# A change to a kernel

A Trainium2 kernel in Tile. Each change is traced through the code before it is run; then its result is given, and at the end why.

## The inputs

From the reference program:

~~~python
D_MODEL = 1024
BATCH = 1
SEQ = 512
DEPTH = 1
GLA_HEADS = 4
GLA_DK = 128
GLA_DV = 256
GLA_GATE_RANK = 16
GLA_GATE_NORM = 16.0
GLA_CHUNK = 64
SWA_HEADS = 16
SWA_KV_HEADS = 4
SWA_HEAD_DIM = 64
SWA_WINDOW = 128
SWA_BLOCK = 128
ROPE_THETA = 500000.0
ROPE_DIM = SWA_HEAD_DIM // 4
PEER_HEADS = 8
PEER_NKEYS = 128
PEER_EXPERTS = PEER_NKEYS * PEER_NKEYS
PEER_QDIM = 256
PEER_TOPK = 16
PEER_TOKEN_BLOCK = 128
NORM_EPS = 1e-6
GLA_KW = GLA_HEADS * GLA_DK
GLA_VW = GLA_HEADS * GLA_DV
SWA_QW = SWA_HEADS * SWA_HEAD_DIM
SWA_KVW = SWA_KV_HEADS * SWA_HEAD_DIM
IN_SPLITS = (GLA_KW, GLA_KW, GLA_VW, GLA_VW, GLA_GATE_RANK, SWA_QW, SWA_KVW, SWA_KVW, D_MODEL, D_MODEL)
IN_WIDTH = sum(IN_SPLITS)
IN_SPLIT_POINTS = tuple(int(v) for v in np.cumsum(IN_SPLITS)[:-1])
kernel_name = 'hybrid_gla_swa_sink_peer'
_drawn_inputs = setup_inputs
def setup_inputs(seed: int = 0) -> dict:
    key = jax.random.key(seed)
    ks = jax.random.split(key, 17)
    f32 = jnp.float32
    nrm = lambda k, shape, scale: jax.random.normal(k, shape, f32) * scale
    return {
        'x': nrm(ks[0], (BATCH, SEQ, D_MODEL), 1.0),
        'norm_mix_g': 1.0 + nrm(ks[1], (DEPTH, D_MODEL), 0.02),
        'w_in': nrm(ks[2], (DEPTH, D_MODEL, IN_WIDTH), D_MODEL ** -0.5),
        'w_gk2': nrm(ks[3], (DEPTH, GLA_GATE_RANK, GLA_KW), GLA_GATE_RANK ** -0.5),
        'b_gk': nrm(ks[4], (DEPTH, GLA_KW), 0.1),
        'gla_norm_g': 1.0 + nrm(ks[5], (DEPTH, GLA_DV), 0.02),
        'q_norm_g': 1.0 + nrm(ks[6], (DEPTH, SWA_HEAD_DIM), 0.02),
        'k_norm_g': 1.0 + nrm(ks[7], (DEPTH, SWA_HEAD_DIM), 0.02),
        'attn_sinks': nrm(ks[8], (DEPTH, SWA_HEADS), 0.1),
        'w_branch_a': nrm(ks[9], (DEPTH, GLA_VW, D_MODEL), GLA_VW ** -0.5),
        'w_branch_b': nrm(ks[10], (DEPTH, SWA_QW, D_MODEL), SWA_QW ** -0.5),
        'w_out': nrm(ks[11], (DEPTH, D_MODEL, D_MODEL), D_MODEL ** -0.5),
        'norm_ffn_g': 1.0 + nrm(ks[12], (DEPTH, D_MODEL), 0.02),
        'w_peer_q': nrm(ks[13], (DEPTH, D_MODEL, PEER_HEADS * PEER_QDIM), D_MODEL ** -0.5),
        'peer_sub_keys': nrm(ks[14], (DEPTH, PEER_HEADS, 2, PEER_NKEYS, PEER_QDIM // 2), (PEER_QDIM // 2) ** -0.5),
        'peer_u': nrm(ks[15], (DEPTH, PEER_EXPERTS, D_MODEL), D_MODEL ** -0.5),
        'peer_v': nrm(ks[16], (DEPTH, PEER_EXPERTS, D_MODEL), D_MODEL ** -0.5),
    }
def setup_inputs(seed=0):
    import zlib
    import numpy as np
    out = dict(_drawn_inputs(seed))
    spreads = {}
    factors = {'norm_mix_g': 3.965,
     'b_gk': 4.169,
     'gla_norm_g': 8.0,
     'q_norm_g': 8.0,
     'k_norm_g': 8.0,
     'attn_sinks': 8.0,
     'norm_ffn_g': 8.0,
     'w_peer_q': 3.943,
     'peer_sub_keys': 3.952,
     'peer_u': 4.374,
     'peer_v': 3.92}
    for name, (base, spread) in spreads.items():
        noise = np.random.default_rng([zlib.crc32(name.encode()), seed]).standard_normal(out[name].shape)
        drawn = base * np.exp(spread * noise) if base else spread * noise
        out[name] = __import__('jax').numpy.asarray(drawn.astype(out[name].dtype))
    for name, factor in factors.items():
        out[name] = (out[name] * factor).astype(out[name].dtype)
    return out
~~~

## The kernel

This version passes the check below. Parts that the changes do not touch are left out, as marked.

~~~python
from contextlib import ExitStack
import numpy as np
import concourse.bass as bass
import concourse.tile as tile
from concourse import mybir
from concourse._compat import with_exitstack
F32 = mybir.dt.float32
F32R = mybir.dt.float32r
BF = mybir.dt.bfloat16
I32 = mybir.dt.int32
U32 = mybir.dt.uint32
AF = mybir.ActivationFunctionType
OP = mybir.AluOpType
AX = mybir.AxisListType
PSUM = bass.MemoryType.PSUM
DRAM = bass.MemoryType.DRAM
D = 1024
T = 512
NT = 4
KB = 8
EPS = 1e-6
NEG = -1e30
SM = dict(gmix=(0, 8), gffn=(8, 16), glag=(16, 18), bgk=(18, 22), qg=(22, 86), kg=(86, 150),
          sink=(150, 166), cos=(166, 198), sin=(198, 230))
NSM = 230
WB = (2, 3)
NGA = 6
NXU = 6
XNB = {0: (0, 1, 2, 3), 1: (4, 5), 2: (6, 7)}
RS = (2, 2, 3, 4, 5, 5, 5, 6, 6, 7, 8, 9, 9, 9, 11, 11, 11, 11, 12, 12, 12, 14, 14, 14, 15, 16)
DVELO = 20
NWARM = 11
POOLLO = 6
DS = (1, 3, 5, 7, 9, 11, 13, 16)
LO = ((0, 2, 16, 0), (2, 2, 8, 32), (4, 4, 4, 48), (8, 8, 1, 64))
GH = [[f"gk{h}", f"gq{h}", f"gv{h}", f"gv{h}"] for h in range(4)]
UNITS = (["skv"] * 4 + ["glr"] + ["sq"] * 8 + ["gr"] * 8 + ["gb"] * 8
         + GH[0] + GH[1] + ["wb"] * WB[0] + GH[2] + ["wb"] * (WB[1] - WB[0]) + GH[3] + ["wb"] * (8 - WB[1])
# ... lines 39 to 52 stand in the diff
XG = 24
XR = 128 // XG
XS = -(-128 // XR)
XP_ = XG * XR
TG = 128 + XG
TB = 128 - XG
TD = T - TG
CT, CL = 32, 8
NGR = (TD - 128) // 4
NCT = (TD - 128 - CL) // CT
GA, GB = NCT * 4 * CT, (1 + 128 // CL) * 4 * CL
GO = GA + 4 * CL
assert NCT * CT + CL == TD - 128
CQ = CT // 4
PIECES = [(0, GA, 0, NCT * CT, CT), (GA, GA + GB, NCT * CT, TD, CL)] if CL < CT else [(0, GA + GB, 0, TD, CT)]
PHASES = [(0, N0), (N0, N0 + 20), (N0 + 20, NB)]
KEEP = N0 // 2 - NRP
VORD = [[*range(2 * KEEP, N0), *range(2 * KEEP)] if lo == 0 else [*range(lo, hi)] for lo, hi in PHASES]
QORD = [b // 4 for o in VORD for b in o[::4]]
DENSE = [(kind, b) for (lo, hi), o in zip(PHASES, VORD) for kind in "UV" for b in (range(lo, hi) if kind == "U" else o)]
assert KEEP % 2 == 0 and N0 % 4 == 0
@with_exitstack
def tile_block(ctx, tc, xT, wst, smalls, wgk2, keysT, uT, vv, uv_rows, out):
    nc = tc.nc
    ctx.enter_context(tc.manual_schedule())
    P = ctx.enter_context(tc.tile_pool(name="keep", bufs=1, side="left"))
    PS = ctx.enter_context(tc.tile_pool(name="psum", bufs=1, space=PSUM))
    sF = ctx.enter_context(ExitStack())
    F = sF.enter_context(tc.tile_pool(name="front", bufs=1, side="right"))
    xt = F.tile([128, KB, T], F32, name="xt", tag="gr")
    sm = P.tile([128, NSM], F32, name="sm")
    nc.sync.dma_start(sm, smalls)
    def S(n):
        return sm[:, SM[n][0]:SM[n][1]]
    ones = F.tile([128, 128], F32, name="ones")
    nc.vector.memset(ones, 1.0)
    eps = P.tile([128, 1], F32, name="eps")
    nc.vector.memset(eps, EPS)
    jp = F.tile([128, 128], I32, name="jp")
    nc.gpsimd.iota(jp, pattern=[[1, 128]], base=0, channel_multiplier=-1)
    ident = P.tile([128, 128], F32, name="ident")
    nc.vector.tensor_scalar(ident, jp, 0.0, None, op0=OP.is_equal)
    DR = ctx.enter_context(tc.tile_pool(name="scratch", bufs=1, space=DRAM))
    g3 = DR.tile([NB // 4 * 128 * 512, 1], F32, name="g3")
    zero = F.tile([128, 128], F32, name="zero")
    nc.gpsimd.memset(zero, 0.0)
    zq = [0]
    def zero_fill():
        if zq[0] < 16:
            nc.sync.dma_start(g3.rearrange("(n p a b) c -> n p a (b c)", n=16, p=128, b=128)[zq[0]],
                              zero[:, None, :].to_broadcast([128, 8, 128]))
            zq[0] += 1
    class Stream:
        def __init__(self, nraw, nsp, ahead):
            self.src, self.raw, self.hi, self.sp = [], {}, {}, {}
            self.nraw, self.nsp, self.ahead = nraw, nsp, ahead
            self.nd = self.nh = self.ns = 0
            self.lo_eng = lambda u: nc.gpsimd
            self.defer, self.goal, self.more = False, 0, 0
        def tile(self, tag, dt, u, n):
            k = u - len(UNITS)
            if k >= 0 and k % (n + 1) == n:
                return Dn.tile([128, 1024], dt, name=f"{tag}{u}", tag=tag + "x", bufs=1)
            return P.tile([128, 1024], dt, name=f"{tag}{u}", tag=tag, bufs=n)
        def dmas(self, n):
            while self.nd < min(n, len(self.src)):
                r = self.tile("raw", F32, self.nd, self.nraw)
                if self.nd:
                    nc.sync.dma_start(r, self.src[self.nd])
                self.raw[self.nd] = r
                self.nd += 1
        def first(self, u, j):
            if j == 0:
                self.hi[u] = self.tile("whi", F32R, u, self.nsp)
                self.sp[u] = (self.hi[u], P.tile([128, 1024], F32R, name=f"wlo{u}", tag="wlo", bufs=self.nsp))
                self.nh = self.ns = u + 1
            hi, lo = [x[:, j * 512:(j + 1) * 512] for x in self.sp[u]]
            r = self.raw[u][:, j * 512:(j + 1) * 512]
            nc.scalar.copy(hi, r)
            nc.vector.tensor_tensor(lo, r, hi.bitcast(F32), OP.subtract)
        def his(self, n):
            while self.nh < min(n, len(self.src)):
# ... lines 135 to 140 left out
        def splits(self, n):
            while self.ns < min(n, len(self.src)):
# ... lines 143 to 241 left out
    def x_norm():
# ... lines 243 to 257 left out
        for r, p, m in ((rt[:, 0], sst[:, 0:NT], rt[:, 1]), (rb, ssq, Bt[:, 1])):
            nc.scalar.activation(r, p, AF.Ln, bias=eps, scale=1.0 / D)
            nc.scalar.activation(r, r, AF.Exp, scale=-0.5)
            newton(r, p, 1.0 / D, m)
# ... lines 262 to 324 left out
        raw = sq[:, :, c * 512:(c + 1) * 512]
# ... lines 326 to 367 left out
    def fillers():
        while fill:
# ... lines 370 to 454 left out
    def step(n=1):
        for _ in range(n):
            while side:
# ... lines 458 to 462 left out
    def flush():
        while side:
            step()
    wait = [0]
    def tick():
        wait[0] -= 1
        while wait[0] <= 0 and side:
# ... lines 470 to 522 left out
    late, fill = [], []
    def gr_act(d):
        fill.append(lambda: nc.scalar.activation(gb[:, d], gr[:, d], AF.Tanh, scale=0.5))
        late.append(d)
    def gr_late():
        while fill:
            fill.pop(0)()
        while late:
            d = late.pop(0)
# ... lines 532 to 558 left out
    while fill:
# ... lines 560 to 774 left out
    xtok = XP.tile([128, D], F32, name="xtok")
    xtk2 = XP.tile([128, D], F32, name="xtk2", tag="xtk2")
    misc = XP.tile([128, 512], F32, name="misc")
    w3 = XP.tile([128, 128], F32, name="w3")
    x2d = DR.tile([XP_, D], F32, name="x2d")
    x1s = DR.tile([128, NT, D], F32, name="x1s")
    x1t = F.tile([128, NT, D], F32, name="x1t", tag="gb")
    sR = ctx.enter_context(ExitStack())
    RA = sR.enter_context(tc.tile_pool(name="work", bufs=1, side="left"))
    def slot(dt=F32, name="oo", n=1024):
# ... lines 785 to 819 left out
    nc.scalar.activation(rb, ssq, AF.Ln, bias=eps, scale=1.0 / D)
    nc.scalar.activation(rb, rb, AF.Exp, scale=-0.5)
    newton(rb, ssq, 1.0 / D, misc)
# ... lines 823 to 881 left out
    for hp in range(17):
# ... lines 883 to 903 left out
        if hp == NXU - 1:
# ... lines 905 to 908 left out
            Dn = ctx.enter_context(tc.tile_pool(name="dense", bufs=1, side="right"))
            R = sR.enter_context(tc.tile_pool(name="route", bufs=1, side="left"))
            idf = R.tile([128, NT, 2, 16, 8], BF, name="idf")
            idd = R.tile([128, NT, 16, 8], BF, name="idd")
            iof = R.tile([128, 128], F32, name="iof")
# ... lines 914 to 919 left out
        if hp == 9:
            c16 = R.tile([128, 16, 8], BF, name="c16")
            clo = R.tile([128, 16, 8], BF, name="clo")
# ... lines 923 to 938 left out
    pb = R.tile([128, 2, NT, 128], BF, name="pb")
# ... lines 940 to 954 left out
    def eq_mult(t, sd):
        eq = R.tile([128, 16, 128], BF, name="eq", tag="eq", bufs=1)
# ... lines 957 to 964 left out
    def decode(t):
        ij = R.tile([128, 2, 128], F32, name="ij", tag="ij", bufs=2)
# ... lines 967 to 979 left out
        eg = R.tile([128, 2, 128], F32, name="eg", tag="eg")
# ... lines 981 to 993 left out
        ijg = R.tile([128, 3, 128], F32, name="ijg", tag="ijg", bufs=2)
# ... lines 995 to 998 left out
    def place(ij):
        r4 = R.tile([128, 128], I32, name="r4")
        tk = R.tile([128, 4], I32, name="tk")
        nc.gpsimd.iota(tk[:, 0:1], pattern=[[0, 1]], base=0, channel_multiplier=1)
        nc.vector.tensor_scalar(tk[:, 1:2], tk[:, 0:1], 128 - CL, None, OP.bitwise_and)
        tf = R.tile([128, 4], F32, name="tf")
# ... lines 1005 to 1011 left out
        f = R.tile([128, 128], F32, name="pf")
# ... lines 1013 to 1064 left out
    def route():
# ... lines 1066 to 1074 left out
        mx = R.tile([128, 32], F32, name="gmax")
        nc.vector.tensor_copy(mx, b32[:, :, 0])
        nc.vector.tensor_tensor(b32, b32, mx[:, :, None].to_broadcast([128, 32, 16]), OP.subtract)
        nc.vector.tensor_copy(kh(pbf[:, 0]), posu.rearrange("p t h k -> p t k h"))
        pos_ = positions()
        next(pos_)
        dve[0] += 4.5
        yield
        next(pos_, None)
        dve[0] += 3.5
        yield
        d3 = decode(3)
        for i, c in enumerate((2.4, 0.9, 0.5, 2.7, 0.9, 0.5)):
            if i == 0:
                nc.scalar.activation(b32, b32, AF.Exp)
            next(d3)
            dve[0] += c
            yield
        ss = R.tile([128, 32], F32, name="gsum")
        nc.vector.tensor_reduce(ss, b32, AX.X, OP.add)
        nc.vector.reciprocal(ss, ss)
        nc.vector.tensor_tensor(b32, b32, ss[:, :, None].to_broadcast([128, 32, 16]), OP.mult)
        next(d3, None)
        dve[0] += 4.5
        scs.extend((h, k) for h in range(8) for k in range(16))
        yield
        d1 = decode(1)
        for c in (2.4, 0.9, 0.5, 2.7, 0.9, 0.5):
            next(d1)
            dve[0] += c
            yield
        next(d1)
        dve[0] += 0.8
        yield
        d0 = decode(0)
        for c in (2.4, 0.9, 0.5, 2.7, 0.9, 0.5):
            next(d0)
            dve[0] += c
            yield
        next(d0, None)
        dve[0] += 0.5
        next(d1, None)
        for i in range(AHEAD):
            onehot(i)
            dve[0] += 1.62
            yield
        dec = None
        for i in range(NGR):
            t = (TG + 4 * i) // 128 + 1
            k = i - (128 * (t - 1) - TG) // 4 if t > 2 else i
            if t < NT - 1 and k in DS:
                if k == DS[0]:
                    dec = decode(t)
                next(dec, None)
                dve[0] += 1.15
            if i + AHEAD < NGR:
                onehot(i + AHEAD)
                dve[0] += 1.62
            gmm(i)
            pe[0] += 0.896
            yield
    late, early, used, acc2 = [False], [0], [-1], []
    held, more = [False], []
    nxt, born, end, en = [], {}, [False], [0]
    sel = XP.tile([128, XG], F32, name="sel")
    nc.gpsimd.tensor_tensor(sel, ident[:, 0:XG], ident[:, XG:2 * XG], OP.add)
    for r in range(2, XR):
        nc.gpsimd.tensor_tensor(sel, sel, ident[:, r * XG:(r + 1) * XG], OP.add)
    nc.gpsimd.memset(misc[:, 384:384 + 2 * XS], 0.0)
    pend = []
    def gates():
        for h, w in pend:
            nc.scalar.activation(h, h, AF.Gelu)
            nc.scalar.activation(h, h, AF.Copy, scale=w)
        pend.clear()
    def gather():
        slots = [("v", s_) for s_ in range(128)] + [("y", s_) for s_ in range(XS)]
        n_ = len(slots)
        use = {"v": (128, hd, wgt, eidx), "y": (XP_, hd2, wgt2, eid2)}
        xs_ = {"v": xtok}
        acc = {"v": XP.tile([128, D], F32, name="accv", tag="xtk2")}
        nc.sync.dma_start(acc["v"], x1s[:, 0])
# ... lines 1157 to 1163 stand in the diff
                            pool_, tag, k_ = (P, "hlo", 1) if end[0] and en[0] % 3 == 0 else (Dn, "gbuf", 2)
                            en[0] += end[0]
# ... lines 1166 to 1172 stand in the diff
                        out=rows[n], out_offset=None, in_=uv_rows,
                        in_offset=bass.IndirectOffsetOnAxis(ap=ix[:, slots[n][1]:slots[n][1] + 1], axis=0))
                    n += 1
                    pool[0] += 1.5
                    born[n - 1] = max(pe[0], pool[0])
                    xfer(2.54)
        def product(k):
            if k == 112:
                xs_["y"] = Lt.tile([128, D], F32, name="xtk3")
                nc.sync.dma_start(xs_["y"][0:XP_, :], x2d)
            kind, s_ = slots[k]
            m, h_, w_, _ = use[kind]
            cur, hc = rows[k][0:m, 0:D], h_[0:m, s_:s_ + 1]
            nc.vector.scalar_tensor_tensor(cur, cur, 1.0, xs_[kind][0:m, :], OP.mult, OP.mult, accum_out=hc)
            pend.append((hc, w_[0:m, s_:s_ + 1]))
            if late[0]:
                gates()
            dve[0] += 1.22
            used[0] = k
        def addition(k):
            gates()
            kind, s_ = slots[k]
            m, h_, w_, _ = use[kind]
            cur = rows.pop(k)[0:m, D:]
            if kind == "y" and s_ == 0:
                acc["y"] = Lt.tile([128, D], F32, name="accy")
                nc.vector.tensor_scalar(acc["y"][0:m, :], cur, h_[0:m, 0:1], None, op0=OP.mult)
            else:
                a_ = acc[kind][0:m, :]
                nc.vector.scalar_tensor_tensor(a_, cur, h_[0:m, s_:s_ + 1], a_, OP.mult, OP.add)
            if kind == "v" and s_ == 127:
                nc.sync.dma_start(out[0:128, :], acc["v"])
            dve[0] += 1.31
            if k + 1 == early[0]:
                early[0] = 0
            issue(k + 1)
        issue(0)
        pu, pv = 0, 0
        more.append(lambda: issue(pv))
        nxt[:] = [0]
        yield
        while pv < n_:
            if pu < n_ and pu - pv < (2 if end[0] else 1):
                product(pu)
                pu += 1
            else:
                addition(pv)
                pv += 1
            nxt[:] = [pu] if pu == pv < n_ else []
            yield
        acc2.append(acc["y"])
    ring, gts, wrs, ws, accs = {}, {}, {}, {}, {}
    later, two = [], [None]
    def get(kind, b):
        assert DENSE[pos[0] - base] == (kind, b)
        pos[0] += 1
        xfer(1.27)
        return st.get(pos[0] - 1)
    def h_step(b, each=None):
        w = get("U", b)
        if LEAD <= b < N0 and b % 2 == 0:
            if b % 4 == 0 or two[0] is None:
                two[0] = PS.tile([128, 2, 512], F32, name="hp2", tag="S2")
            bank = two[0][:, b % 4 // 2]
        else:
            bank = PS.tile([128, 512], F32, name="hp", tag=f"M{(b // 2 if LEAD <= b < N0 else b) % 2}")
        ps = proj(w, XN, n=TD, c0=TG, bank=bank, each=each)
        p = b // 2
        spill = p < KEEP
        if b % 2 == 0:
            if spill:
                ring[p] = Dn.tile([128, 2, TD], F32, name="hw", tag="hw", bufs=2)
                Dn.tile([128, 8], F32, name="dpad", tag="dpad", bufs=1)
            else:
                ring[p] = Dn.tile([128, 2, TD], F32, name="ring", tag="ring", bufs=NRP)
        gates()
        nc.scalar.activation(ring[p][:, b % 2], ps[:, :TD], AF.Gelu)
        pe[0] += 24 * (TD / 2400 + 0.014)
        if spill and b % 2:
            nc.scalar.dma_start(hs[p], ring.pop(p).rearrange("p i t -> p (i t)"))
# ... lines 1253 to 1256 left out
    def h_load(p):
        if p < KEEP:
            ring[p] = Dn.tile([128, 2, TD], F32, name="ring", tag="ring", bufs=NRP)
# ... lines 1260 to 1311 left out
    def feed():
        due[0] += per[0]
        while due[0] >= 1:
# ... lines 1315 to 1319 left out
    def pump():
        for x in (dve, dma, pool):
            x[0] = max(x[0], pe[0] - SLACK)
        for _ in range(2):
            if side and (early[0] or not held[0]) and max(dve[0], dma[0], pool[0] - (0 if late[0] else POOLQ)) < pe[0] + SLACK:
                if nxt and not late[0] and pe[0] < born[nxt[0]] + LAND:
# ... lines 1326 to 1365 left out
    for ph, (b0, b1) in enumerate(PHASES):
        vo = VORD[ph]
        for b in range(b0, b1):
# ... lines 1369 to 1380 left out
            if b == N0 - TAIL - 6:
                late[0] = held[0] = True
            if b == N0 - TAIL - 1:
                while early[0]:
                    step()
                sR.close()
                Lt = ctx.enter_context(tc.tile_pool(name="late", bufs=1, side="right"))
                yT = Lt.tile([128, 8, TD], F32, name="yT")
            if b == N0 - GL:
                assert next(r_, 0) == 0
                while gout:
# ... lines 1392 to 1394 left out
                held[0] = False
# ... lines 1396 to 1405 left out
        while later:
# ... lines 1407 to 1411 left out
        end[0] = last
        for k in range(len(vo) - 2 if last else len(vo)):
# ... lines 1414 to 1422 left out
                w_b(vo[k + 2] // 2)
            v_step(b, k == 0, k == len(vo) - 1)
            if k == len(vo) - 1 and not last:
                sum_phase(ph)
            pump()
            if b == NB - 6:
                xr = P.tile([128, 4, D], F32, name="xr", tag="hhi")
                nc.sync.dma_start(xr[0:TB, 1], x1s[XG:, 1])
                nc.sync.dma_start(xr[0:XG, 0], x1s[0:XG, 1])
                nc.sync.dma_start(xr[:, 2:4], x1s[:, 2:4])
    wl_ = [get("V", NB - 2), get("V", NB - 1)]
    trs = []
    for c in range(7, -1, -1):
        for i in range(2):
            v_mm(c, NB - 2 + i, wl_[i], False, i == 1)
        trs.append(finish(c))
        if len(trs) > 2:
            trs.pop(0)()
        step(2)
    for f in trs:
        f()
    flush()
    for hf in range(2):
        ch = slice(hf * 512, (hf + 1) * 512)
        ps = PS.tile([128, 512], F32, name="xo", tag=f"M{1 - hf}")
        nc.tensor.matmul(ps[0:XG, :], sel[0:XP_, :], acc2[0][0:XP_, ch], start=True, stop=True)
        nc.vector.tensor_tensor(xr[0:XG, 0, ch], xr[0:XG, 0, ch], ps[0:XG, :], OP.add)
        nc.sync.dma_start(out[128:TG, ch], xr[0:XG, 0, ch])
def layout(inputs):
    f = np.float32
    A = {k: np.asarray(v) for k, v in inputs.items()}
    x = A["x"][0]
    win = A["w_in"][0]
    o = np.cumsum([0, 512, 512, 1024, 1024, 16, 1024, 256, 256, 1024, 1024])
    gq, gk, gv, gr, _, sq, sk, sv, ga, gb = [win[:, o[j]:o[j + 1]] for j in range(10)]
    heads = []
    for b in range(8):
        h = 8 * (b // 4) + b % 4
        heads += [h, h + 4]
    cols = np.concatenate([np.arange(h * 64, h * 64 + 64) for h in heads])
    sq = sq[:, cols]
    def ws(w):
        n = w.shape[1] // 128
        return w.reshape(8, 128, n, 128).transpose(2, 1, 0, 3).reshape(n, 128, 1024)
    def tm(w, kk):
        n = w.shape[1]
        return w.reshape(8 // kk, kk, 128, n).transpose(0, 2, 1, 3).reshape(8 // kk, 128, kk * n)
    parts = {"gr": ws(gr), "gb": ws(gb), "ga": ws(ga), "wa": ws(A["w_branch_a"][0]), "wb": ws(A["w_branch_b"][0][cols]),
             "wo": ws(A["w_out"][0]), "wpq": ws(A["w_peer_q"][0]), "glr": ws(win[:, o[4]:o[4] + 128]),
             "sq": np.concatenate([tm(sq[:, :512], 2), tm(sq[:, 512:], 2)]),
             "skv": tm(np.concatenate([sk, sv], 1), 2)}
    for h in range(4):
        parts[f"gk{h}"] = ws(gk[:, h * 128:h * 128 + 128])
        parts[f"gq{h}"] = ws(gq[:, h * 128:h * 128 + 128])
        parts[f"gv{h}"] = tm(gv[:, h * 256:h * 256 + 256], 4)
    n, wst = {}, []
    for u in UNITS:
        wst.append(parts[u][n.get(u, 0)])
        n[u] = n.get(u, 0) + 1
    inv = (f(500000.0) ** (-np.arange(0, 16, 2, dtype=f) / f(16))).astype(f)
    ang = np.arange(T, dtype=f)[:, None] * inv[None, :]
    col = lambda v: v.reshape(-1, 128).T
    row = lambda v: np.broadcast_to(v, (128, v.size))
    tab = lambda a: a.reshape(NT, 128, 8).transpose(1, 0, 2).reshape(128, 32)
    so = [8 * kvb + 4 * ab + hf * 2 + j for kvb in range(2) for hf in range(2) for ab in range(2) for j in range(2)]
    smalls = np.concatenate([col(A["norm_mix_g"][0]), col(A["norm_ffn_g"][0]), col(A["gla_norm_g"][0]),
                             col(A["b_gk"][0]), row(A["q_norm_g"][0]), row(A["k_norm_g"][0]),
                             row(A["attn_sinks"][0][so]), tab(np.cos(ang)), tab(np.sin(ang))], 1)
    U, V = A["peer_u"][0], A["peer_v"][0]
    C = np.ascontiguousarray
    return {
        "xT": C(x.T.reshape(8, 128, T).transpose(1, 0, 2)),
        "wst": C(np.stack(wst)),
        "smalls": C(smalls),
        "wgk2": C(A["w_gk2"][0]),
        "keysT": C(A["peer_sub_keys"][0].reshape(16, 128, 128).transpose(2, 0, 1)),
        "uT": C(U.reshape(128, 128, 8, 128).transpose(0, 3, 2, 1).reshape(128, 128, 1024)),
        "vv": C(V.reshape(128, 128, 1024)),
        "uv_rows": np.concatenate([U, V], 1),
    }
def kernel(**inputs):
    import concourse.bacc as _bacc
    from concourse.bass_utils import run_bass_kernel_spmd as _run
    nc = _bacc.Bacc("TRN2", target_bir_lowering=False, num_devices=1)
    arrays, args = {}, []
    for name, a in layout(inputs).items():
        arrays[f"in_{name}_dram"] = a
        args.append(nc.dram_tensor(f"in_{name}_dram", a.shape, mybir.dt.from_np(a.dtype), kind="ExternalInput").ap())
    args.append(nc.dram_tensor("out_0_dram", (T, D), F32, kind="ExternalOutput").ap())
    with tile.TileContext(nc) as tc:
        tile_block(tc, *args)
    r = _run(nc, [arrays], core_ids=[0])
    return r.results[0]["out_0_dram"].reshape(1, T, D)
~~~

## The check

Each version is built for the chip and then run in the instruction-level simulator with its race detector on. The run must end, and the outputs must be finite and agree with the reference within bounds. A version can fail by a data race, a semaphore race, a deadlock, NaN or inf, wrong values, a read of memory that it has not written, or a refusal by the build. The simulator fills memory that was never written with NaN and refuses most reads of bytes that still belong to an earlier tile. Tile gives a tile its slot at its first write; tiles of one tag take their slots in the order in which the code first writes them, while other ready work may be reordered; a deadlock over slots is found when the kernel is built.

## Change 1, to the kernel above

~~~diff
--- before.py
+++ after.py
@@ -39,14 +39,14 @@
          + ["ga"] * NGA + ["wa", "ga"] * (8 - NGA) + ["wa"] * NGA + ["wo"] * 8 + ["wpq"] * 16)
 NB = 128
 N0 = 88
-NRP = 10
+NRP = 6
 NOO = 4
 AHEAD = 3
 LEAD = 17
 TAIL = 5
 SLACK = 3.0
 DUTY = 0.97
-LAND = 14.0
+LAND = 10.0
 POOLQ = 9.0
 GL = 6
 HD = (3, 2, 2, 3, 2, 2, 2, 0, 0)
@@ -1157,7 +1157,7 @@
         rows, grp, n = {}, None, 0
         def issue(k):
             nonlocal grp, n
-            while not held[0] and n < min(n_, k + (3 if late[0] else 2) + 2 * end[0]):
+            while not held[0] and n < min(n_, k + 3 + 2 * end[0]):
                 for i in range(min(2 if late[0] else 1, n_ - n)):
                     if late[0]:
                         if i == 0:
@@ -1166,7 +1166,7 @@
                             grp = pool_.tile([128, 2, 2 * D], F32, name="rows", tag=tag, bufs=k_)
                         rows[n] = grp[:, i]
                     else:
-                        rows[n] = R.tile([128, 2 * D], F32, name="row", tag="er", bufs=2)
+                        rows[n] = R.tile([128, 2 * D], F32, name="row", tag="er", bufs=3)
                         early[0] = n + 1
                     ix = use[slots[n][0]][3]
                     nc.gpsimd.indirect_dma_start(
~~~

### Trace

1. The diff, hunk by hunk.
 - `NRP = 10` becomes 6. It sets the `ring` tag's `bufs`, `KEEP`, `VORD`, `QORD` and `DENSE`, and the number of pairs spilled to `hs`.
 - `LAND = 14.0` becomes 10.0, a threshold in `pump`.
 - The `issue` limit goes from `k + 2` to `k + 3` while `late[0]` is false.
 - The `row` tile, tag `er` in pool `R`, goes from 2 to 3 buffers.

2. Constants. `KEEP = N0 // 2 - NRP` is 44 - 6 = 38, formerly 34. The assert `KEEP % 2 == 0 and N0 % 4 == 0` holds. Phase 0 of `VORD` is 76..87 followed by 0..75. `o[::4]` picks 76, 80, 84, 0, 4 and so on, all multiples of 4, so the quads stay whole. `PHASES` does not use `NRP`: it stays (0, 88), (88, 108), (108, 128).

3. Space. A ring tile is 2 * 360 * 4 = 2880 bytes per partition, since TD = 512 - 152 = 360. Four fewer give back 11520 bytes in `Dn`. One more `row` costs 2048 * 4 = 8192 bytes in `R`. `Dn` and `R` are opened together at `hp == NXU - 1`, so the net is 3328 bytes less. Nothing grows past the old footprint.

4. Early gather rows. Does the third row ever ask for a fourth slot? `issue(0)` fills n = 0, 1, 2. `addition(0)` pops row 0 and then calls `issue(1)`, whose limit is 4, so row 3 follows the last read of row 0 and takes its slot. In the middle, `addition(50)` calls `issue(51)`, limit 54: rows 51, 52, 53 are live. `more` calls `issue(pv)`, limit pv + 3. Three buffers match.

5. Hand-over to the late rows. `held[0]` stops `issue` from `b == N0 - TAIL - 6`, which is 77. At b = 82 the loop `while early[0]: step()` drains the remaining rows. `early[0] = n + 1` is evaluated before `n += 1`, so it equals the last row's index plus one, and `k + 1 == early[0]` clears it at that row's addition. Three rows drain as two did, before `sR.close()`. `LAND` only shifts when a step is emitted; the waits on the gather are generated from the accesses.

6. Ring in phase 0. Pairs p = 0..37 satisfy `spill = p < KEEP`, go into `hw` with two buffers and leave by `nc.scalar.dma_start(hs[p], ...)`. Pairs 38..43 take `ring`: six tiles, six slots. The V pass starts with blocks 76..87, exactly those pairs, and `h_load(p)` takes ring slots for the spilled ones. The lines placing `h_load` are left out; the printed count fits here.

7. Ring in phase 1. How many pairs does its U loop write? The U loop is `for b in range(b0, b1)` with b = 88..107, so p = 44..53: ten pairs. None is below 38, so each even b runs `ring[p] = Dn.tile([128, 2, TD], F32, name="ring", tag="ring", bufs=NRP)`. The old value of 10 matches exactly; now there are six slots. `DENSE` confirms the order: all U blocks of a phase, then all its V blocks, and `get` asserts that order.

8. Run by hand. At b = 88 pair 44 takes a slot, at b = 90 pair 45, and at b = 98 pair 49 takes the sixth. At b = 100 pair 50 needs a slot at its first write, `nc.scalar.activation(ring[p][:, b % 2], ps[:, :TD], AF.Gelu)`. Phase 0's pairs can be finished by then, but the next slot belongs to pair 44 of this same phase. The printed V loop, with `w_b(vo[k + 2] // 2)` and `v_step` over vo = 88..107, comes after the whole U loop.

9. Could pair 44 be released earlier? `ring.pop(p)` is printed only under `if spill and b % 2`. The bodies of `w_b` and `feed` are left out, so an early consumer is not excluded, but the printed V loop calls `w_b` two blocks ahead, after all twenty U blocks. `ctx.enter_context(tc.manual_schedule())` keeps the written order. ScalarE, a strict FIFO in the Trainium skill's PSUM page, would stand at the Gelu for b = 100. TensorE would stop in later U blocks on the banks that Gelu must empty, so it never reaches the V matmuls, and pair 44 is freed only by work written after that Gelu. The wait is circular. Phase 2 has ten pairs as well.

10. Weighing. The row change balances at three slots, the space falls, and `LAND` moves only emission. The ring needs more than six live pairs in phases 1 and 2 but has six slots, on every schedule that keeps the written order. The forecast is a slot deadlock found at build time, with the unprinted `w_b` placement as the residual doubt.

Verdict before the run: it deadlocks (chance of passing: 7 in 100).

### Result

The version deadlocked.

~~~text
DeadlockException: Deadlock detected!
Tile ring_14181 (needed by I-14182, InstActivation from kernel.py::1249) is waiting for a slot of tag 'ring' (without tag= or offset=, a tile's tag is its name) of pool 'dense' (bufs=6); all of that tag's slots are held by ring_13695, ring_13779, ring_13861, ring_13941, ring_14021, ring_14101.
Tile rows_14220 (needed by I-14223, InstDMACopy from kernel.py::1172) is waiting for a slot of tag 'gbuf' of pool 'dense' (bufs=2); all of that tag's slots are held by rows_14060, rows_14140.
Tile raw289_14314 (needed by I-14315, InstDMACopy from kernel.py::121) is waiting for a slot of tag 'raw' of pool 'keep' (bufs=3); all of that tag's slots are held by raw285_14154, raw286_14191, raw287_14234.
Tile hp_14236 (needed by I-14237, InstMatmult from kernel.py::197) is waiting for a slot of tag 'M0' of pool 'psum' (bufs=1); all of that tag's slots are held by hp_14156.
If the tiles on a line above must be live at the same time, raise bufs= for their tag or give some of them another tag.
  line 1512, in kernel: with tile.TileContext(nc) as tc:
~~~

## Trying a fix

Steps 7 and 8 found it: `ring_14181` is pair 50 at b = 100, and the six holders under bufs=6 are pairs 44 to 49. `NRP = 6` set it off. More slots are needed once phase 1 begins; `Lt`, opened at b = 82, can supply them.

~~~diff
--- before.py
+++ after.py
@@ -1244,4 +1244,6 @@
                 ring[p] = Dn.tile([128, 2, TD], F32, name="hw", tag="hw", bufs=2)
                 Dn.tile([128, 8], F32, name="dpad", tag="dpad", bufs=1)
+            elif p >= N0 // 2 and (p - N0 // 2) % 10 >= NRP:
+                ring[p] = Lt.tile([128, 2, TD], F32, name="ringl", tag="ringl", bufs=10 - NRP)
             else:
                 ring[p] = Dn.tile([128, 2, TD], F32, name="ring", tag="ring", bufs=NRP)
~~~

Each later phase gets six `ring` and four `ringl` slots for ten pairs; pairs 60 to 63 reuse those of 50 to 53. `Lt` grows by 11520 bytes, exactly what `Dn` gave up, so their sum matches the passing kernel, while the third `row` is paid for before `Lt` opens. The message names phase 1 tiles, so phase 0 had passed its slots. Left-out spill and load lines, never simulated with KEEP = 38, are the main risk. Chance of passing: 83 in 100.

The patched version passed the check.

The run confirms that six `ring` and four `ringl` slots carry both later phases, with phase 0 spilling 38 pairs; it was a simulator run, not one on a chip. The patch cures the fault and keeps every line of the change. From b = 82 on it gives up the saved space: `Lt` takes back 11520 bytes, after `sR.close()` has freed the third row. Another place is the `bufs` of the `ring` tiles, set to 10 apart from `KEEP`, if that fits. `LAND` was not tested alone.

## Why change 1 failed

The rule comes from the message: tiles that must be live together need that many slots. `DENSE` puts all U blocks of a phase before its V blocks, so a phase that spills nothing needs a slot for each pair that it writes before it can release its first one. Before the change `NRP = 10` equalled the ten pairs of phases 1 and 2, although `PHASES` does not depend on it.

On a chip. The build stops while the instructions are being ordered, so no program exists and nothing reaches a chip.

The trace in hindsight. The trace's verdict was right. Steps 7 and 8 decided it: ten pairs against six slots, first refusal at the seventh pair of phase 1. Step 9 rested on the unprinted `w_b` and `feed` bodies and on a reading of `manual_schedule`; the six held slots settle that no consumer frees the first pair before pair 50 needs a slot, and the wait for M0 bears out its claim that TensorE stops on banks. Step 6 relied on unprinted `h_load` calls, and the patched version, which keeps `NRP = 6` and 38 spilled pairs, bears it out. Its pass with three `er` buffers, `k + 3` and `LAND = 10.0` also bears out steps 4 and 5. The shortage of phase 2 in step 10 was not reached in the failing version; the patched version gives both phases ten slots by the same branch.

To carry over. When a constant that sizes a ring is lowered, count for every phase the tiles that are live together before the phase can release its first one, not only for the phase whose spill bound follows the constant. Here phase 0 shrank with `NRP`, while phases 1 and 2 still needed more than six.
